# A change to a kernel

A Trainium2 kernel in raw Bass. Each change is traced through the code before it is run; then its result is given, and at the end why.

## The inputs

From the reference program:

~~~python
D_MODEL = 1024
BATCH = 1
SEQ = 1024
DEPTH = 1
DEC_BATCH = 8
DEC_SEQ = 1
PAST_LEN = 2048
PAGE_SIZE = 128
HEADS_A = 16
KV_HEADS_A = 4
GROUP_A = HEADS_A // KV_HEADS_A
HEAD_DIM_A = D_MODEL // HEADS_A
WINDOW = 128
HEADS_B = 4
DK_B = D_MODEL // 2 // HEADS_B
DV_B = D_MODEL // HEADS_B
GATE_RANK = 16
GATE_TEMP = 16.0
GLA_CHUNK = 64
PEER_HEADS = 8
N_KEYS = 128
N_EXPERTS = N_KEYS * N_KEYS
PEER_TOPK = 16
PEER_DKEY = 256
PEER_DHALF = PEER_DKEY // 2
PEER_BLOCK = 256
EPS = 1e-6
COLS = (HEADS_A * HEAD_DIM_A, KV_HEADS_A * HEAD_DIM_A, KV_HEADS_A * HEAD_DIM_A,
        HEADS_B * DK_B, HEADS_B * DK_B, HEADS_B * DV_B, HEADS_B * DV_B,
        GATE_RANK, D_MODEL, D_MODEL)
IN_COLS = sum(COLS)
kernel_name = "hybrid_swa_gla_peer_step"
_drawn_inputs = setup_inputs
def setup_inputs(seed: int = 0) -> dict:
    key = jax.random.key(seed)
    ks = jax.random.split(key, 20)
    f32 = jnp.float32
    nrm = lambda k, shape, scale: jax.random.normal(k, shape, f32) * scale
    return {
        "x_prompt": nrm(ks[0], (BATCH, SEQ, D_MODEL), 1.0),
        "x_sample": nrm(ks[1], (DEC_BATCH, DEC_SEQ, D_MODEL), 1.0),
        "cache_k_win": nrm(ks[2], (DEPTH, DEC_BATCH, WINDOW, KV_HEADS_A, HEAD_DIM_A), 1.0),
        "cache_v_win": nrm(ks[3], (DEPTH, DEC_BATCH, WINDOW, KV_HEADS_A, HEAD_DIM_A), 1.0),
        "state_gla": nrm(ks[4], (DEPTH, DEC_BATCH, HEADS_B, DK_B, DV_B), 1.0),
        "norm1_g": 1.0 + nrm(ks[5], (DEPTH, D_MODEL), 0.05),
        "w_in": nrm(ks[6], (DEPTH, D_MODEL, IN_COLS), D_MODEL ** -0.5),
        "w_gla_gate": nrm(ks[7], (DEPTH, GATE_RANK, HEADS_B * DK_B), GATE_RANK ** -0.5),
        "b_gla_gate": nrm(ks[8], (DEPTH, HEADS_B * DK_B), 0.1),
        "attn_sinks": nrm(ks[9], (DEPTH, HEADS_A), 0.5),
        "gla_norm_g": 1.0 + nrm(ks[10], (DEPTH, DV_B), 0.05),
        "w_out": nrm(ks[11], (DEPTH, D_MODEL, D_MODEL), D_MODEL ** -0.5),
        "norm2_g": 1.0 + nrm(ks[12], (DEPTH, D_MODEL), 0.05),
        "peer_wq": nrm(ks[13], (DEPTH, D_MODEL, PEER_HEADS * PEER_DKEY), D_MODEL ** -0.5),
        "peer_subkeys": nrm(ks[14], (DEPTH, PEER_HEADS, 2, N_KEYS, PEER_DHALF), PEER_DHALF ** -0.5),
        "peer_u": nrm(ks[15], (DEPTH, N_EXPERTS, D_MODEL), D_MODEL ** -0.5),
        "peer_v": nrm(ks[16], (DEPTH, N_EXPERTS, D_MODEL), 0.5),
        "final_norm_g": 1.0 + nrm(ks[17], (D_MODEL,), 0.05),
    }
def setup_inputs(seed=0):
    import zlib
    import numpy as np
    out = dict(_drawn_inputs(seed))
    spreads = {}
    factors = {}
    for name, (base, spread) in spreads.items():
        noise = np.random.default_rng([zlib.crc32(name.encode()), seed]).standard_normal(out[name].shape)
        drawn = base * np.exp(spread * noise) if base else spread * noise
        out[name] = __import__('jax').numpy.asarray(drawn.astype(out[name].dtype))
    for name, factor in factors.items():
        out[name] = (out[name] * factor).astype(out[name].dtype)
    return out
~~~

## The kernel

This version passes the check below. Parts that the changes do not touch are left out, as marked.

~~~python
import numpy as np
import concourse.bass as bass
from concourse import mybir
from contextlib import ExitStack
P = 128
D = 1024
KC = D // P
SEQ = 1024
NS = 8
TILES = SEQ // P
CH = (2, 2, 2, 2)
NCH = len(CH)
TM = max(CH)
SC = 2
ST = TM
FIRST = [sum(CH[:c]) for c in range(NCH)]
CM = TM * P
HA, KVH, HD, W = 16, 4, 64, 128
HB, DK, DV = 4, 128, 256
# ... lines 20 to 22 left out
PH, NK, TOPK = 8, 128, 16
PAIRS = PH * TOPK
NEAR = 4
CANDS = NEAR * TOPK + (TOPK - NEAR) * NEAR
HC = 2 * PH
# ... lines 28 to 35 left out
FMB = 19
N_OUT = 7
C_ID, C_DIST, C_RESET, C_MASK = 0, 128, 384, 512
C_IOTA = C_MASK + 8 * 128
# ... lines 40 to 44 left out
GROUP = 16
DIAGS = 4
XS = FIRST[SC] + CH[SC] - 1
# ... lines 48 to 53 stand in the diff
SEG_QUAD = [sum(SEG_ITEMS[:i]) // 2 for i in range(len(SEGS))]
QU = sum(SEG_ITEMS) // 2
QUADS = QU + LAG + TAIL
ITEMS = [(i, k) for i, n in enumerate(SEG_ITEMS) for k in range(n)]
SEG_OF = {s: i for i, s in enumerate(SEGS)}
# ... lines 59 to 74 left out
        for kind, at in (("u", q), ("v", q - LAG)):
# ... lines 76 to 99 left out
class Signal:
    def __init__(self, sem, keys):
        self.sem, self.keys, self.n = sem, {k: i + 1 for i, k in enumerate(keys)}, 0
    def at(self, key):
        return self.keys[key]
    def did(self, key):
        self.n += 1
        assert self.keys[key] == self.n, (key, self.keys[key], self.n)
        return 1
# ... lines 109 to 117 left out
def mixer_order(c):
    NQ = 4 * CH[c]
    at, A, B = [("at", n) for n in range(NQ + 2)], [("factors", n) for n in range(len(gla_units(c)))], [("gla", n) for n in range(len(gla_units(c)))]
    if c == SC:
        at = [at[0]] + [x for n in range(1, NQ + 2) for x in (at[n], ("sat", n - 1))]
    if c or CH[c] != 2:
        return at + [("between", 0), ("gate", 0), ("gate", 1)] + [x for pair in zip(A, B) for x in pair]
    return [("gate", 0), at[0], at[1], ("gate", 1), at[2], A[0], at[3], B[0], at[4], A[1], at[5], B[1], at[6], A[2], at[7], B[2],
            A[3], at[8], B[3], at[9]] + [("ga", u) for u in range(4)] + [("between", 0)]
def together(c):
    return ("between", 0) == mixer_order(c)[-1]
def stages(c):
# ... lines 130 to 149 stand in the diff
        out[k] = lo + (hi - lo) * done // total
        done += w
# ... lines 152 to 166 stand in the diff
        debt += r
        rows.append(max(0, min(2, int(debt + 0.5))))
        debt -= rows[-1]
# ... lines 170 to 176 left out
    kind, u = UNITS[i]
# ... lines 178 to 184 left out
def psum_jobs():
    jobs = []
    for c in range(NCH):
        NQ = 4 * CH[c]
        tm = lambda kind, u, eng: [((kind, c, u, p[0]), eng) for p in pair_jobs(c)]
        for t, _ in tiles_of(c):
# ... lines 191 to 194 left out
        for what, n in mixer_order(c):
# ... lines 196 to 215 left out
            if what == "gla":
                h, t0, nt = gla_units(c)[n]
# ... lines 218 to 233 left out
        for kind in ("rb", "gb"):
            for u in range(4):
                jobs += tm(kind, u, "act")
        for t, _ in tiles_of(c):
            jobs += [(("uT", c, t, g), "act") for g in range(2)]
        for u in range(4):
            jobs += tm("wo", u, "dve")
        for t, _ in tiles_of(c):
            jobs += [(("n2T", c, t, g), "act") for g in range(2)]
# ... lines 243 to 248 stand in the diff
def build(nc, a, o):
    fp32, u32, bf16 = mybir.dt.float32, mybir.dt.uint32, mybir.dt.bfloat16
    ALU, ACT, AX = mybir.AluOpType, mybir.ActivationFunctionType, mybir.AxisListType
    SL = slopes()
    ctx = ExitStack()
    with ctx:
        def sb(name, shape, dt=fp32):
            return ctx.enter_context(nc.sbuf_tensor(name, shape, dt))
        def sem(name):
            return ctx.enter_context(nc.semaphore(name))
# ... lines 259 to 262 left out
        arena = sb("arena", [P, max(8 * CM + 2048, 4096 + 256)])
        kaT = sb("kaT", [P, 2, P + CM])
        va = sb("va", [P, 1 + TM, KVH * HD])
        qbT = sb("qbT", [P, HB, CM])
        kbT = sb("kbT", [P, HB, CM])
        bTb = sb("bTb", [P, max(HB * CM, 2048)])
# ... lines 269 to 275 left out
        val = sb("val", [P, 1 + TM, HC, TOPK])
        idx = sb("idx", [P, 1 + TM, HC, TOPK], u32)
        eidx = sb("eidx", [P, 2, TM, PAIRS], u32)
        gate = sb("gate", [P, 2, TM, PAIRS])
        gateS = sb("gateS", [NS, PAIRS])
        eidS = sb("eidS", [NS, PAIRS])
# ... lines 282 to 308 left out
        gs = sb("gs", [P, PH])
# ... lines 310 to 326 left out
        iota = cst[:, C_IOTA:C_IOTA + TOPK]
# ... lines 328 to 347 left out
        qh = arena[:, 0:2 * CM].rearrange("p (n t) -> p n t", n=2)
        tmp = arena[:, 2 * CM:3 * CM].rearrange("p (t n) -> p t n", n=NK)
# ... lines 350 to 353 left out
        keysT = bTb[:, 0:2048].rearrange("p (q n) -> p q n", q=HC)
        Pb = Pbb[:, :].rearrange("p (n i s) -> p n i s", n=2, i=4)
        vS = bTb[:, 0:2048].rearrange("p (b c) -> p b c", b=NS)
        sig = Pbb[:, D:2 * D].rearrange("p (n i c) -> p n i c", n=2, i=2)
        onehot = Pbb[:, :].rearrange("p (h k j) -> p h k j", h=PH, k=TOPK)
        g2b = Pbb[:, D:2 * D]
        kwin = qz[:, :, :, :].rearrange("p h a b -> p (h a b)")
# ... lines 361 to 366 stand in the diff
        vsum = ctx.enter_context(nc.psum_tensor("vsum", [P, D], fp32))
        jobs = psum_jobs()
        full = Signal(sem("full"), [k for k, _ in jobs])
        evac = {e: Signal(sem(f"evac_{e}"), [k for k, who in jobs if who == e]) for e in ("act", "dve", "sat")}
# ... lines 371 to 374 left out
        def room(pe, key):
            n = number[key] - BANKS
            if n >= 0:
                before = jobs[n][0]
                pe.wait_ge(evac[owner[before]].sem, evac[owner[before]].at(before))
            return B(key)
        def emptied(eng, key):
            eng.wait_ge(evac[owner[key]].sem, evac[owner[key]].at(key))
        def filled(eng, key):
            eng.wait_ge(full.sem, full.at(key))
# ... lines 385 to 390 stand in the diff
        d_w = [sem(f"d_w{i}") for i in range(WR)]
        d_kv = sem("d_kv")
        d_vS = sem("d_vS")
# ... lines 394 to 396 left out
        d_hs = sem("d_hs")
# ... lines 398 to 400 left out
        STORES = [1 + (c == SC) for c in CC]
        stored = lambda c: 16 * sum(STORES[:c + 1])
        init = sem("init")
        ss1 = Signal(sem("ss1"), [(c, i) for c in CC for i in range(2)])
        n_tok = Signal(sem("n_tok"), both)
        nq = [(c, n) for c in CC for n in range(4 * CH[c])]
        nm_ready = Signal(sem("nm_ready"), nq)
        p_ready = Signal(sem("p_ready"), nq)
        smx = Signal(sem("smx"), ["nm", "p"])
        smp = Signal(sem("smp"), ["p"])
        y_ready = Signal(sem("y_ready"), [*CC])
        t_ready = Signal(sem("t_ready"), [*CC])
# ... lines 413 to 415 left out
        d_ready = Signal(sem("d_ready"), gk)
        e_ready = Signal(sem("e_ready"), gk)
        k_ready = Signal(sem("k_ready"), gk)
        sc_ready = Signal(sem("sc_ready"), [(c, n, j) for c, n in gk for j in range(gla_units(c)[n][2])])
# ... lines 420 to 425 stand in the diff
        gate_used = {k: i for i, k in enumerate(gates_k)}
        sig_ready = Signal(sem("sig_ready"), gates_k)
        sig_used = Signal(sem("sig_used"), gates_k)
        u_ready = Signal(sem("u_ready"), [*CC])
        ssO = Signal(sem("ssO"), [*CC])
# ... lines 431 to 439 stand in the diff
        slot_used = [sem(f"slot_used{r}") for r in range(RING)]
        d_n2 = [sem(f"d_n2{i}") for i in range(2)]
        d_h = [sem(f"d_h{i}") for i in range(2)]
# ... lines 443 to 464 left out
        def pool_quad(pool, q):
            rows = [("u", 2 * q + j) for j in range(2)] if q < QU else []
            if 0 <= q - LAG < QU:
                rows += [("v", 2 * (q - LAG) + j) for j in range(2)]
# ... lines 469 to 475 stand in the diff
                        pool.wait_ge(picked.sem, picked.at(tile_at(SEGS[i])))
                if SEGS[i] == "S":
                    at = ixS[:, k:k + 1]
# ... lines 479 to 483 left out
                pool.indirect_dma_start(out=ring[r], out_offset=None, in_=a["u"] if kind == "u" else a["v"],
                                        in_offset=bass.IndirectOffsetOnAxis(ap=at, axis=0)).then_inc(gathered[r], 16)
        def pool_program(pool):
# ... lines 487 to 496 left out
            pool.sem_inc(init, 1)
# ... lines 498 to 527 left out
        def sp_program(sp):
            quad = [0]
            def quads(to):
                while quad[0] < to:
                    sp_quad(sp, quad[0])
                    quad[0] += 1
# ... lines 534 to 542 left out
            for c in CC:
                NG = len(gla_units(c))
                for i, (kind, u) in enumerate(UNITS):
# ... lines 546 to 587 left out
                    if (kind, u) == ("rb", 1):
                        sp.wait_ge(e_ready.sem, e_ready.at((c, NG - 1)))
                        sp.dma_start(keysT, a["keysT"]).then_inc(d_keys, 16)
                    if (kind, u) == ("rb", 1) and c == NCH - 1:
                        sp.wait_ge(outs.sem, outs.at("state"))
                        sp.dma_start(o["kp"], kwin).then_inc(d_out, 16)
                        sp.dma_start(o["vp"], va[:, CH[c], :]).then_inc(d_out, 16)
                        sp.dma_start(o["sp"].rearrange("h p d -> p h d"), state[:, :, :]).then_inc(d_out, 16)
                    if (kind, u) == ("wo", 0):
# ... lines 597 to 600 left out
                        if c == SC:
                            sp.dma_start(vog[0:NS, ST, :], a["xs"]).then_inc(d_r[c], 16)
                        sp.dma_start(g2b, a["g2"].partition_broadcast(P)).then_inc(d_g2, 16)
                    if (kind, u) == ("wq", 1):
# ... lines 605 to 607 left out
                        sp.dma_start(o["h"][rows, :].rearrange("(t p) d -> p t d", p=P), vog[:, 0:CH[c], :]).then_inc(d_hs, 16)
                        if c == SC:
                            sp.dma_start(o["h"][SEQ:SEQ + NS, :], vog[0:NS, ST, :]).then_inc(d_hs, 16)
                        quads(MARKS[c][("n2", 1)])
                        sp.wait_ge(n2_all.sem, n2_all.at(c))
                        sp.dma_start(o["n2"][rows, :].rearrange("(t p) d -> p t d", p=P), oa[:, 0:CH[c], :]).then_inc(d_ns, 16)
                        if c == SC:
                            sp.dma_start(o["n2"][SEQ:SEQ + NS, :], oa[0:NS, ST, :]).then_inc(d_ns, 16)
                    if (kind, u) == ("wq", 2) and c + 1 < NCH:
# ... lines 617 to 623 stand in the diff
            for i in range(S0):
                sp.wait_ge(d_st[i], 16 * (NS // S0))
            sp.wait_ge(d_out, 16 * N_OUT)
        def pe_quad(pe, q):
            if not 0 <= q - LAG < QU:
                return
            mm = nc.tensor.matmul
# ... lines 631 to 653 left out
        def pe_sample_attention(pe, i):
            mm, tr = nc.tensor.matmul, nc.tensor.transpose
            if i == 0:
                pe.wait_ge(knew, 1)
                ps = room(pe, ("sS",))
                for half in range(2):
                    lo = half * 64
# ... lines 661 to 690 left out
        def pe_sample_gla(pe, beside):
            mm, tr = nc.tensor.matmul, nc.tensor.transpose
# ... lines 693 to 713 left out
        def pe_program(pe):
            mm, tr = nc.tensor.matmul, nc.tensor.transpose
            quad = [0]
            def quads(to):
                while quad[0] < to:
                    pe_quad(pe, quad[0])
                    quad[0] += 1
# ... lines 721 to 724 left out
            def token_major(c, kind, u, p):
# ... lines 726 to 729 left out
                for i in range(n):
                    lo = CH[c] * P if R == NS else (p0 + i) * P
                    for k in range(KC):
                        last = mm(ps[0:R, i * UC:(i + 1) * UC], nT[:, k, lo:lo + R], w[:, k, :], start=(k == 0), stop=(k == KC - 1))
                last.then_inc(full.sem, full.did(key))
# ... lines 735 to 738 left out
            def turn(key, t, R, g):
# ... lines 740 to 743 left out
                last.then_inc(full.sem, full.did(key))
            pe.wait_ge(d_cst, 48)
            for c in CC:
                CT, NQ = CH[c] * P, 4 * CH[c]
# ... lines 748 to 755 stand in the diff
                    for g in range(2):
                        turn(("nT", c, t, g), t, R, g)
                for t, R in tiles_of(c):
                    emptied(pe, ("nT", c, t, 1))
                for b in range(FMB):
# ... lines 761 to 768 left out
                    last.then_inc(full.sem, full.did(("fm", c, b)))
# ... lines 770 to 772 left out
                def attention(n):
                    beside("at", n, 0)
                    if n < NQ:
                        t, q = n // 4, n % 4
                        Q, half = q // 2, q % 2
                        lo = half * 64
                        for g in range(2):
# ... lines 780 to 783 left out
                            last.then_inc(full.sem, full.did(("S", c, n, g)))
# ... lines 785 to 826 left out
                            .then_inc(full.sem, full.did(("gate", c, h)))
# ... lines 828 to 831 left out
                        last.then_inc(full.sem, full.did(("gateS",)))
                before = []
                def recurrence(n):
                    h, t0, nt = gla_units(c)[n]
# ... lines 836 to 908 left out
                for q in range(HC + 1):
                    beside("q", q)
                    if q < HC:
# ... lines 912 to 914 left out
                        for k in range(KC):
                            last = mm(ps[:, 0:wide], w[:, k, (q % 2) * P:(q % 2 + 1) * P], nT[:, k, 0:wide], start=(k == 0), stop=(k == KC - 1))
                        last.then_inc(full.sem, full.did(("q", c, q)))
                    if q >= 1:
# ... lines 919 to 934 stand in the diff
            A = nc.scalar.activation
            for m, at in GROUP_QUAD.items():
                if at + 1 == q:
# ... lines 938 to 941 left out
                    A(ag[:, m % 2, 0:width], dg[:, m % 2, 0:width], ACT.Gelu).then_inc(gelu_done, 1)
            for x in (2 * (q + 1 - LAG), 2 * (q + 1 - LAG) + 1):
# ... lines 944 to 950 left out
                A(diag[:, n % DIAGS, :], ident, ACT.Copy, scale=wgt[:, m % 2, k % GROUP:k % GROUP + 1]).then_inc(diag_ready, 1)
            for i, s in enumerate(SEGS):
                if SEG_QUAD[i] + SEG_ITEMS[i] // 2 + LAG + 1 == q:
# ... lines 954 to 957 left out
                    A(fs[0:R, i % 2, 1:2], fs[0:R, i % 2, 0:1], ACT.Sqrt, scale=1.0 / D, bias=epst[0:R, 0:1]).then_inc(y_rms, 1)
        def act_program(act):
            A = nc.scalar.activation
            quad = [0]
            def quads(to):
                while quad[0] < to:
                    act_quad(act, quad[0])
                    quad[0] += 1
            def copy(dst, key, src, scale=1.0):
                A(dst, src, ACT.Copy, scale=scale).then_inc(evac["act"].sem, evac["act"].did(key))
            def norm_stats(c, i, src):
# ... lines 969 to 971 left out
                A(rs1[:, :], st1[:, :], ACT.Sqrt, scale=1.0 / D, bias=epst[:, 0:1]).then_inc(ss1.sem, ss1.did((c, i)))
            def evac_turn(kind, c, g, t, R):
                key = (kind, c, t, g)
                ps = filled(act, key)
                lo = CH[c] * P if R == NS else t * P
                copy(nT[:, 4 * g:4 * g + 4, lo:lo + R], key, ps[:, 0:4 * R].rearrange("p (k r) -> p k r", k=4))
            def sigmoid(kind, c, u, p):
# ... lines 979 to 982 left out
                if s >= 2:
                    act.wait_ge(sig_used.sem, sig_used.at(gates_k[s - 2]))
                A(sig[0:R, s % 2, 0:n, :], ps[0:R, 0:n * UC].rearrange("p (i c) -> p i c", i=n), ACT.Silu if kind == "rb" else ACT.Sigmoid)\
# ... lines 986 to 1003 stand in the diff
                for b in range(FMB):
                    beside("fm", b)
                    if c and b == 12:
# ... lines 1007 to 1087 left out
                def decays(n):
                    h, t0, nt = units[n]
# ... lines 1090 to 1096 left out
                def recurrence(n):
                    h, t0, nt = units[n]
# ... lines 1099 to 1133 left out
                if c == SC:
                    act.drain()
                    for b in range(NS):
# ... lines 1137 to 1141 left out
                        act.sem_inc(s0a.sem, s0a.did(b))
# ... lines 1143 to 1151 left out
                A(rsO[:, :, :], stO[:, :, :], ACT.Sqrt, scale=1.0 / DV, bias=epst[:, 0:1]).then_inc(ssO.sem, ssO.did(c))
# ... lines 1153 to 1166 left out
                    for g in range(2):
                        evac_turn("n2T", c, g, t, R)
                for q in range(HC):
# ... lines 1170 to 1179 stand in the diff
            for t, R in tiles_of(NCH - 1)[1:]:
                quads(MARKS[NCH - 1][("rt", 11)] + 6)
                route_exp(NCH - 1, t, R)
            quads(QUADS)
        def dve_quad(dve, q):
            v = nc.vector
            TT, STT = v.tensor_tensor, v.scalar_tensor_tensor
# ... lines 1187 to 1195 left out
            for m, at in GROUP_QUAD.items():
                if at + 2 == q:
                    i, k = ITEMS[2 * at + 1]
                    dve.wait_ge(gelu_done, m + 1)
                    if SEGS[i] == "S":
                        TT(wzS[:, 0::NS + 1], ag[:, m % 2, 0:NS], gT[:, :], ALU.mult).then_inc(wgt_ready, 1)
                    else:
                        c, t = tile_at(SEGS[i])
                        lo = k - GROUP + 1
# ... lines 1205 to 1207 left out
                        TT(wgt[:, m % 2, :], ag[:, m % 2, :], gate[:, c % 2, t, lo:lo + GROUP], ALU.mult).then_inc(wgt_ready, 1)
            for i, s in enumerate(SEGS):
                R = NS if s == "S" else P
                y = acc[0:R, i % 2, :]
                if SEG_QUAD[i] + SEG_ITEMS[i] // 2 + LAG == q:
# ... lines 1213 to 1217 left out
                    TT(y, vsum[0:R, :], y, ALU.add).then_inc(y_sum, 1)
                if SEG_QUAD[i] + SEG_ITEMS[i] // 2 + LAG + 3 == q:
# ... lines 1220 to 1223 left out
                    STT(y, y, f, gfb[0:R, :], ALU.mult, ALU.mult).then_inc(y_out, 1)
            for x in (2 * (q - LAG), 2 * (q - LAG) + 1):
# ... lines 1226 to 1231 left out
                else:
                    row_used(dve, ("v", DVE_ROWS[i][before - 1]))
                dve.wait_ge(wgt_ready, m + 1)
# ... lines 1235 to 1274 stand in the diff
            v.tensor_single_scalar(piu[:, 0], posu, 4, ALU.logical_shift_right)
            v.tensor_single_scalar(piu[:, 1], posu, 2, ALU.logical_shift_right)
            v.tensor_single_scalar(piu[:, 2], posu, TOPK - NEAR, ALU.bitwise_and)
            v.tensor_single_scalar(piu[:, 3], posu, NEAR - 1, ALU.bitwise_and)
# ... lines 1279 to 1281 left out
            v.scalar_tensor_tensor(pij[:, 0], pif[:, 1], float(NEAR - TOPK), pif[:, 0], ALU.add, ALU.max)
            v.scalar_tensor_tensor(pij[:, 1], pif[:, 0], float(NEAR), pif[:, 2], ALU.is_lt, ALU.mult)
            dve.drain()
            TT(pij[:, 1], pij[:, 1], pif[:, 3], ALU.add)
# ... lines 1286 to 1316 stand in the diff
            TT, TS, STT = v.tensor_tensor, v.tensor_scalar, v.scalar_tensor_tensor
            done = lambda x, key: x.then_inc(evac["sat"].sem, evac["sat"].did(key))
            if i == 1:
                ps = filled(dve, ("sS",))
                done(TS(SsT, ps[:, 0:P], HD ** -0.5, None, ALU.mult), ("sS",))
            if i == 3:
# ... lines 1323 to 1329 left out
                TT(smS[:, 2:3], smS[:, 1:2], nsinkP[:, :], ALU.subtract).then_inc(smx.sem, smx.did("nm"))
            if i == 4:
# ... lines 1332 to 1336 left out
                TS(Ps, Ps, smS[:, 5:6], None, ALU.mult).then_inc(smx.sem, smx.did("p"))
# ... lines 1338 to 1348 left out
        def dve_sample_gla(dve, beside, gate_a):
# ... lines 1350 to 1354 left out
            dve.sem_inc(outs.sem, outs.did("kSn"))
            for b in range(NS + 1):
# ... lines 1357 to 1359 left out
                if b < NS:
# ... lines 1361 to 1370 left out
                    dve.sem_inc(s0n.sem, s0n.did(b))
                if b:
                    for g in range(2):
# ... lines 1374 to 1376 left out
                        done(v.tensor_copy(x, ps[0:NS, :]) if b == 1 else v.tensor_tensor(x, x, ps[0:NS, :], ALU.add), key)
                    dve.drain()
            v.tensor_copy(vog[0:NS, ST, :], ogS).then_inc(og_ready, 1)
# ... lines 1380 to 1393 stand in the diff
            dve.drain()
            for t in range(n):
                v.max_index(at(idx, t, 8), at(val, t, 8), room_[0:R, t, :])
            dve.drain()
        def dve_program(dve):
            v = nc.vector
            TT, TS, STT = v.tensor_tensor, v.tensor_scalar, v.scalar_tensor_tensor
            done = lambda x, key: x.then_inc(evac["dve"].sem, evac["dve"].did(key))
            quad = [0]
            def quads(to):
                while quad[0] < to:
                    dve_quad(dve, quad[0])
                    quad[0] += 1
# ... lines 1407 to 1410 left out
            TS(nsink[:, :], nsink[:, :], -1.0, None, ALU.mult)
            TS(nsinkP[:, :], nsinkP[:, :], -1.0, None, ALU.mult)
            for c in CC:
                CT, NQ, units = CH[c] * P, 4 * CH[c], gla_units(c)
# ... lines 1415 to 1422 stand in the diff
                dve.drain()
                for t, R in tiles_of(c):
                    TS(oa[0:R, t, :], oa[0:R, t, :], rs1[0:R, t:t + 1], None, ALU.mult).then_inc(n_tok.sem, n_tok.did((c, t)))
                beside("norm", 1)
                for t, R in tiles_of(c):
                    lo = CT if R == NS else t * P
                    for g in range(2):
                        key = ("nT", c, t, g)
                        ps = filled(dve, key)
                        gain = g1c[:, 4 * g:4 * g + 4].rearrange("p (k o) -> p k o", o=1).broadcast_to((P, 4, R))
                        done(TT(nT[:, 4 * g:4 * g + 4, lo:lo + R], ps[:, 0:4 * R].rearrange("p (k r) -> p k r", k=4), gain, ALU.mult), key)
                if c:
# ... lines 1435 to 1441 stand in the diff
                    for t, R in tiles_of(c - 1)[1:]:
                        gates(dve, c - 1, t, R)
                    dve.sem_inc(routed.sem, routed.did(c - 1))
                beside("va", 0)
# ... lines 1446 to 1455 left out
                def attention(n):
                    beside("at", n, 0)
                    if n < NQ:
                        t, q, s = n // 4, n % 4, n % 4
                        for g in range(2):
                            key = ("S", c, n, g)
                            ps = filled(dve, key)
                            if g == 0 and n >= 2:
                                dve.wait_ge(full.sem, full.at(("PT", c, n - 2, 1)))
# ... lines 1465 to 1534 left out
                def differences(n):
                    h, t0, nt = units[n]
# ... lines 1537 to 1557 left out
                def factors(n):
                    h, t0, nt = units[n]
# ... lines 1560 to 1570 left out
                def recurrence(n):
                    h, t0, nt = units[n]
# ... lines 1573 to 1632 left out
                for u in range(4):
                    beside(*(("gb", u + 1) if u < 3 else ("mg", 0)))
                    for p0, n, R in pair_jobs(c):
# ... lines 1636 to 1639 left out
                        TT(x, x, sig[0:R, gate_used[key] % 2, 0:n, :], ALU.mult).then_inc(sig_used.sem, sig_used.did(key))
# ... lines 1641 to 1643 left out
                dve.sem_inc(u_ready.sem, u_ready.did(c))
# ... lines 1645 to 1653 left out
                dve.sem_inc(h_ready.sem, h_ready.did(c))
# ... lines 1655 to 1660 left out
                for t, R in tiles_of(c):
                    STT(oa[0:R, t, :], vog[0:R, t, :], rs1[0:R, t:t + 1], g2b[0:R, :], ALU.mult, ALU.mult)\
                        .then_inc(n2_ready.sem, n2_ready.did((c, t)))
                dve.drain()
                dve.sem_inc(n2_all.sem, n2_all.did(c))
# ... lines 1666 to 1672 stand in the diff
                        key = ("sR", g)
                        best(dve, filled(dve, key), 4, NS, ST, 4 * g, key, tmpS)
                dve.wait_ge(d_hs, stored(c))
                steps = [0]
# ... lines 1677 to 1683 left out
            for t, R in tiles_of(NCH - 1)[1:]:
                late = [base]
# ... lines 1686 to 1691 left out
            dve.sem_inc(routed.sem, routed.did(NCH - 1))
# ... lines 1693 to 1695 left out
        def _(sp):
            sp_program(sp)
        @block.gpsimd
        def _(pool):
            pool_program(pool)
        @block.tensor
        def _(pe):
            pe_program(pe)
        @block.scalar
        def _(act):
            act_program(act)
        @block.vector
        def _(dve):
# ... lines 1709 to 1713 left out
    at = HA * HD
# ... lines 1715 to 1731 left out
    for kind, u in UNITS:
# ... lines 1733 to 1758 left out
~~~

## The check

Each version is built for the chip and then run in the instruction-level simulator with its race detector on. The run must end, and the outputs must be finite and agree with the reference within bounds. A version can fail by a data race, a semaphore race, a deadlock, NaN or inf, wrong values, a read of memory that it has not written, or a refusal by the build. The simulator fills memory that was never written with NaN and refuses most reads of bytes that still belong to an earlier tile. The race detector takes semaphore waits and drains, with what follows from them, as order. Queue order serves between TensorE's matmuls and transposes, except in the row-tile case below; on another engine it does not order a compute instruction's write after an earlier compute instruction's read, whatever the distance. It also counts as data races, when nothing orders them, two engines on one PSUM bank and 32-partition quadrant, reads included; two matmuls from different row tiles of one tiling mode into one bank and quadrant; and two Pool instructions in which different Q7 cores both read or both write the same 16 partitions, the cores being counted from each operand's start partition. A wait on an engine's compute instruction covers its earlier compute instructions. Most reads of SBUF or PSUM bytes last written under another tensor's name are refused, padding included.

## Change 1, to the kernel above

~~~diff
--- before.py
+++ after.py
@@ -48,6 +48,9 @@
 MARGIN = 8
 GAPS = 9
 S0 = 4
+HP = 2
+PARTS = PH // HP
+EARLY = 20
 TAIL = 6
 SEGS = list(range(XS + 1)) + ["S"] + list(range(XS + 1, TILES))
 SEG_ITEMS = [NS if s == "S" else PAIRS for s in SEGS]
@@ -130,20 +133,26 @@
     s = c == SC
     tokens = lambda w: w + 6 * s
     out = [(("norm", i), 12) for i in range(2)]
-    out += [(("fm", b), 13 if c == SC + 1 else 10) for b in range(FMB)] + [(("va", 0), tokens(10))]
+    out += [(("fm", b), 13 if c in (1, SC + 1) else 10) for b in range(FMB)] + [(("va", 0), tokens(10))]
     out += [(("at", n, i), (tokens(10) if i == 0 and n % CH[c] == 0 else 10) + 3 * s) for n in range(4 * CH[c] + 2) for i in range(2)]
     out += [(("gate", i), 13) for i in range(3)]
     out += [(("gla", n, i), tokens(10) if i == 4 and ga_after(c, n) is not None else 10) for n in range(len(gla_units(c))) for i in range(6)]
     out += [(("sgla", b), 14) for b in range(NS + 1)] if s else []
     out += [(("rb", u), tokens(13)) for u in range(4)] + [(("gb", u), tokens(13)) for u in range(4)] + [(("mg", 0), 10)]
     out += [(("wo", u), tokens(13)) for u in range(4)] + [(("n2", i), 10) for i in range(2)]
+    if c == 0:
+        for q in range(HC + 1):
+            out += [(("q", q), 4)] + ([(("rp", q // 4 - 1, i), 4) for i in range(3)] if q and q % 4 == 0 else [])
+        return out
     out += [(("q", q), 12) for q in range(HC + 1)] + ([(("sr", g), 18) for g in range(4)] if s else [])
     out += [(("rt", i), 9) for i in range(12)]
     return out
 def marks(c):
     if c == 0:
-        return {k: 0 for k, _ in stages(c)}
-    lo = 0 if c == 1 else SEG_QUAD[SEG_OF[FIRST[c - 1]]] - MARGIN
+        late = [k for k, _ in stages(c)]
+        late = late[late.index(("rp", 0, 2)) + 1:]
+        return {k: 1 + (EARLY - 1) * late.index(k) // len(late) if k in late else 0 for k, _ in stages(c)}
+    lo = EARLY if c == 1 else SEG_QUAD[SEG_OF[FIRST[c - 1]]] - MARGIN
     hi = SEG_QUAD[SEG_OF[FIRST[c]]] - MARGIN
     total, done, out = sum(w for _, w in stages(c)), 0, {}
     for k, w in stages(c):
@@ -152,15 +161,15 @@
     return out
 MARKS = [marks(c) for c in range(NCH)]
 BY_PE = {"norm": 2.0, "fm": 0.8, "va": 0.8, "at": 1.0, "gate": 2.0, "gla": 1.45, "sgla": 1.3, "rb": 0.0, "gb": 0.0, "mg": 0.0,
-         "wo": 0.0, "n2": 0.5, "q": 1.2, "sr": 2.0, "rt": 2.0}
+         "wo": 0.0, "n2": 0.5, "q": 1.2, "sr": 2.0, "rt": 2.0, "rp": 2.0}
 def rows_by_pe():
     rate = [1.0] * QUADS
-    for c in range(1, NCH):
+    for c in range(NCH):
         last = None
         for (key, _) in stages(c):
             if last:
                 for q in range(MARKS[c][last], MARKS[c][key]):
-                    rate[q] = BY_PE[last[0]]
+                    rate[q] = BY_PE[last[0]] if c else 2.0
             last = key
     rows, debt = [], 0.0
     for r in rate:
@@ -243,6 +252,7 @@
         for q in range(HC + 1):
             jobs += [(("q", c, q), "act")] if q < HC else []
             jobs += [(("s", c, q - 1), "dve")] if q >= 1 else []
+            jobs += [(("s1", c, q - 1), "act")] if q >= 1 and c == 0 else []
         if c == SC:
             jobs += [(("sR", g), "dve") for g in range(4)]
     return jobs
@@ -361,6 +371,9 @@
         by_head = lambda x: x.rearrange("p (h k) -> p h k", h=PH)
         cand, cand2 = (by_head(vgb[:, i * PH * CANDS:(i + 1) * PH * CANDS]) for i in range(2))
         small = bTb[:, 0:1920]
+        small0 = arena[:, 3 * CM:3 * CM + 480]
+        late_s = arena[:, 2304:2304 + HC * NK].rearrange("p (q n) -> p q n", q=HC)
+        late_tmp = bTb[:, 1920:2048].rearrange("p (t n) -> p t n", t=1)
         ring = [ringb[:, r * D:(r + 1) * D] for r in range(RING)]
         BANKS = 6
         bank = [ctx.enter_context(nc.psum_tensor(f"bank{i}", [P, 512], fp32)) for i in range(BANKS)]
@@ -385,6 +398,7 @@
             return B(key)
         CC = range(NCH)
         both = [(c, t) for c in CC for t, _ in tiles_of(c)]
+        routes = [(0, 0, part) for part in range(PARTS)] + both[1:]
         d_cst, d_par = sem("d_cst"), sem("d_par")
         d_x = [sem(f"d_x{c}") for c in CC]
         d_r = [sem(f"d_r{c}") for c in CC]
@@ -420,6 +434,7 @@
         s0a = Signal(sem("s0a"), range(NS))
         s0n = Signal(sem("s0n"), range(NS))
         og_ready = sem("og_ready")
+        late_ready = sem("late_ready")
         fmz = sem("fmz")
         knew = sem("knew")
         gates_k = [(k, c, u, p[0]) for c in CC for k in ("ga", "rb", "gb") for u in range(4) for p in pair_jobs(c)]
@@ -431,9 +446,9 @@
         h_ready = Signal(sem("h_ready"), [*CC])
         n2_ready = Signal(sem("n2_ready"), both)
         n2_all = Signal(sem("n2_all"), [*CC])
-        sv_ready = Signal(sem("sv_ready"), both)
-        ex_ready = Signal(sem("ex_ready"), both)
-        picked = Signal(sem("picked"), both)
+        sv_ready = Signal(sem("sv_ready"), routes)
+        ex_ready = Signal(sem("ex_ready"), routes)
+        picked = Signal(sem("picked"), routes)
         routed = Signal(sem("routed"), [*CC])
         outs = Signal(sem("outs"), ["kSn", "kwin", "state"])
         gathered = [sem(f"gathered{r}") for r in range(RING)]
@@ -469,7 +484,9 @@
             for kind, x in rows:
                 i, k = ITEMS[x]
                 r, n = PLACE[(kind, x)]
-                if kind == "u" and k == 0:
+                if kind == "u" and i == 0 and k % (HP * TOPK) == 0:
+                    pool.wait_ge(picked.sem, picked.at((0, 0, k // (HP * TOPK))))
+                elif kind == "u" and k == 0:
                     if SEGS[i] == "S":
                         pool.wait_ge(eT_done, 1)
                     else:
@@ -617,7 +634,9 @@
                         sp.wait_ge(d_ns, stored(c))
                         sp.wait_ge(full.sem, full.at(("n2T", c, tiles_of(c)[-1][0], 1)))
                         load_x(c + 1)
-                quads(MARKS[c][("rt", 0)])
+                        if c == 0:
+                            quads(1)
+                quads(MARKS[c][("rt", 0)] if c else EARLY)
             quads(QUADS)
             for i in range(2):
                 sp.wait_ge(d_y[i], 16 * len(SEGS[i::2]))
@@ -748,8 +767,7 @@
                 wide = CT + (NS if c == SC else 0)
                 _, _, E, Qd, E0, _ = recurrence_room(c)
                 def beside(*point):
-                    if c:
-                        quads(MARKS[c][point])
+                    quads(MARKS[c][point])
                 beside("norm", 0)
                 for t, R in tiles_of(c):
                     pe.wait_ge(n_tok.sem, n_tok.at((c, t)))
@@ -919,16 +937,19 @@
                         m = q - 1
                         emptied(pe, ("q", c, m))
                         ps = room(pe, ("s", c, m))
-                        for t in range(CH[c]):
+                        for t in range(CH[c] if c else 1):
                             last = mm(ps[:, t * P:(t + 1) * P], qh[:, m % 2, t * P:(t + 1) * P], keysT[:, m, :], start=True, stop=True)
                         last.then_inc(full.sem, full.did(("s", c, m)))
+                        if c == 0:
+                            mm(room(pe, ("s1", c, m))[:, 0:P], qh[:, m % 2, P:2 * P], keysT[:, m, :], start=True, stop=True)\
+                                .then_inc(full.sem, full.did(("s1", c, m)))
                 if c == SC:
                     for g in range(4):
                         ps = room(pe, ("sR", g))
                         for i in range(4):
                             last = mm(ps[0:NS, i * P:(i + 1) * P], qSs[:, 4 * g + i, :], keysT[:, 4 * g + i, :], start=True, stop=True)
                         last.then_inc(full.sem, full.did(("sR", g)))
-                for i in range(12):
+                for i in range(12 if c else 0):
                     beside("rt", i)
             quads(QUADS)
         def act_quad(act, q):
@@ -986,18 +1007,19 @@
                     .then_inc(sig_ready.sem, sig_ready.did(key))
                 act.wait_ge(sig_ready.sem, sig_ready.at(key))
                 act.sem_inc(evac["act"].sem, evac["act"].did(key))
-            def route_exp(c, t, R):
-                act.wait_ge(sv_ready.sem, sv_ready.at((c, t)))
+            def route_exp(c, t, R, part=None):
+                key = (c, t) if part is None else (c, t, part)
+                act.wait_ge(sv_ready.sem, sv_ready.at(key))
                 x = gateS[:, :] if R == NS else gate[:, c % 2, t, :]
-                A(x, x, ACT.Exp).then_inc(ex_ready.sem, ex_ready.did((c, t)))
+                x = x if part is None else x[:, part * HP * TOPK:(part + 1) * HP * TOPK]
+                A(x, x, ACT.Exp).then_inc(ex_ready.sem, ex_ready.did(key))
             act.wait_ge(init, 1)
             for c in CC:
                 CT, NQ, units = CH[c] * P, 4 * CH[c], gla_units(c)
                 NG = len(units)
                 Y, Tt, E, _, E0, _ = recurrence_room(c)
                 def beside(*point):
-                    if c:
-                        quads(MARKS[c][point])
+                    quads(MARKS[c][point])
                 beside("norm", 0)
                 act.wait_ge(d_x[c], 32 if c == SC else 16)
                 norm_stats(c, 0, oa)
@@ -1170,10 +1192,22 @@
                     beside("q", q)
                     ps = filled(act, ("q", c, q))
                     if q >= 2:
-                        act.wait_ge(full.sem, full.at(("s", c, q - 2)))
+                        act.wait_ge(full.sem, full.at(("s" if c else "s1", c, q - 2)))
                     if c == SC:
                         A(qSs[:, q, :], ps[:, CT:CT + NS], ACT.Copy)
                     copy(qh[:, q % 2, 0:CT], ("q", c, q), ps[:, 0:CT])
+                    if c == 0 and q:
+                        copy(late_s[:, q - 1, :], ("s1", c, q - 1), filled(act, ("s1", c, q - 1))[:, 0:P])
+                        if q % 4 == 0:
+                            beside("rp", q // 4 - 1, 2)
+                            route_exp(c, 0, P, q // 4 - 1)
+                if c == 0:
+                    beside("rp", PARTS - 1, 2)
+                    copy(late_s[:, HC - 1, :], ("s1", c, HC - 1), filled(act, ("s1", c, HC - 1))[:, 0:P])
+                    route_exp(c, 0, P, PARTS - 1)
+                    act.drain()
+                    act.sem_inc(late_ready, 1)
+                    continue
                 for i in range(12):
                     beside("rt", i)
                 route_exp(c, 0, P)
@@ -1235,40 +1269,44 @@
                 r = row_here(dve, ("v", x))
                 STT(acc[:, i % 2, :], ring[r], wgt[:, m % 2, k % GROUP:k % GROUP + 1], acc[:, i % 2, :], ALU.mult, ALU.add)\
                     .then_inc(slot_used[r], 1)
-        def route_tile(dve, c, t, R, gap):
+        def route_tile(dve, c, t, R, gap, part=None):
             v = nc.vector
             TT = v.tensor_tensor
-            cut = lambda lo, n: small[0:R, lo:lo + n]
-            some = lambda lo, n: cut(lo, n * PAIRS).rearrange("p (a h k) -> p a h k", a=n, h=PH)
-            xf = cut(0, HC * TOPK).rearrange("p (q k) -> p q k", q=HC)
-            piu, pif, pij, e01 = some(256, 4).bitcast(u32), some(768, 4), some(1280, 2), some(1536, 2)
-            posu = by_head(cut(1792, PAIRS).bitcast(u32))
-            vv = val[0:R, t, :, :].rearrange("p (h c) k -> p h c k", c=2)
-            sv = by_head(gateS[0:R, :] if R == NS else gate[:, c % 2, t, :])
-            cd, cd2, oh = cand[0:R, :, :], cand2[0:R, :, :], onehot[0:R]
-            v.tensor_copy(xf, idx[0:R, t, :, :])
+            key = (c, t) if part is None else (c, t, part)
+            h0, n_h = (0, PH) if part is None else (part * HP, HP)
+            n_p, heads = n_h * TOPK, slice(h0, h0 + n_h)
+            scratch = small if part is None else small0
+            cut = lambda lo, n: scratch[0:R, lo * n_p:(lo + n) * n_p]
+            some = lambda lo, n: cut(lo, n).rearrange("p (a h k) -> p a h k", a=n, h=n_h)
+            xf = cut(0, 2).rearrange("p (q k) -> p q k", q=2 * n_h)
+            piu, pif, pij, e01 = some(2, 4).bitcast(u32), some(6, 4), some(10, 2), some(12, 2)
+            posu = cut(14, 1).bitcast(u32).rearrange("p (h k) -> p h k", h=n_h)
+            vv = val[0:R, t, 2 * h0:2 * (h0 + n_h), :].rearrange("p (h c) k -> p h c k", c=2)
+            sv = by_head(gateS[0:R, :] if R == NS else gate[:, c % 2, t, :])[:, heads, :]
+            cd, cd2, oh = cand[0:R, 0:n_h, :], cand2[0:R, 0:n_h, :], onehot[0:R, 0:n_h]
+            v.tensor_copy(xf, idx[0:R, t, 2 * h0:2 * (h0 + n_h), :])
             for lo, hi, js, at in ((0, NEAR, TOPK, 0), (NEAR, TOPK, NEAR, NEAR * TOPK)):
                 n = hi - lo
                 TT(cd[:, :, at:at + n * js].rearrange("p h (i j) -> p h i j", i=n),
-                   vv[:, :, 0, lo:hi].rearrange("p h (k o) -> p h k o", o=1).broadcast_to((R, PH, n, js)),
-                   vv[:, :, 1:2, 0:js].broadcast_to((R, PH, n, js)), ALU.add)
+                   vv[:, :, 0, lo:hi].rearrange("p h (k o) -> p h k o", o=1).broadcast_to((R, n_h, n, js)),
+                   vv[:, :, 1:2, 0:js].broadcast_to((R, n_h, n, js)), ALU.add)
             dve.drain()
-            for h in range(PH):
+            for h in range(n_h):
                 v.max(sv[:, h, 0:8], cd[:, h, :])
             dve.drain()
             gap()
-            for h in range(PH):
+            for h in range(n_h):
                 v.max_index(posu[:, h, 0:8], sv[:, h, 0:8], cd[:, h, :])
             gap()
-            for h in range(PH):
+            for h in range(n_h):
                 v.match_replace(cd2[:, h, :], sv[:, h, 0:8], cd[:, h, :], -3.0e38)
             dve.drain()
             gap()
-            for h in range(PH):
+            for h in range(n_h):
                 v.max(sv[:, h, 8:16], cd2[:, h, :])
             dve.drain()
             gap()
-            for h in range(PH):
+            for h in range(n_h):
                 v.max_index(posu[:, h, 8:16], sv[:, h, 8:16], cd2[:, h, :])
             dve.drain()
             gap()
@@ -1286,31 +1324,32 @@
             x2 = xf.rearrange("p (h c) k -> p h c k", c=2)
             for half in range(2):
                 dve.drain()
-                TT(oh, iota[0:R, :].rearrange("p (a b k) -> p a b k", a=1, b=1).broadcast_to((R, PH, TOPK, TOPK)),
-                   pij[:, half].rearrange("p h (k o) -> p h k o", o=1).broadcast_to((R, PH, TOPK, TOPK)), ALU.is_equal)
+                TT(oh, iota[0:R, :].rearrange("p (a b k) -> p a b k", a=1, b=1).broadcast_to((R, n_h, TOPK, TOPK)),
+                   pij[:, half].rearrange("p h (k o) -> p h k o", o=1).broadcast_to((R, n_h, TOPK, TOPK)), ALU.is_equal)
                 dve.drain()
                 gap()
-                TT(oh, oh, x2[:, :, half:half + 1, :].broadcast_to((R, PH, TOPK, TOPK)), ALU.mult)
+                TT(oh, oh, x2[:, :, half:half + 1, :].broadcast_to((R, n_h, TOPK, TOPK)), ALU.mult)
                 dve.drain()
                 gap()
                 v.tensor_reduce(e01[:, half], oh, axis=AX.X, op=ALU.add)
             dve.drain()
             e = lambda i: e01[:, i].rearrange("p h k -> p (h k)")
-            dst = eidS[0:R, :] if R == NS else eidx[:, c % 2, t, :]
-            v.scalar_tensor_tensor(dst, e(0), float(NK), e(1), ALU.mult, ALU.add).then_inc(picked.sem, picked.did((c, t)))
-            TT(cd[:, :, 0:TOPK], sv, sv[:, :, 0:1].broadcast_to((R, PH, TOPK)), ALU.subtract)
+            dst = eidS[0:R, :] if R == NS else eidx[:, c % 2, t, h0 * TOPK:(h0 + n_h) * TOPK]
+            v.scalar_tensor_tensor(dst, e(0), float(NK), e(1), ALU.mult, ALU.add).then_inc(picked.sem, picked.did(key))
+            TT(cd[:, :, 0:TOPK], sv, sv[:, :, 0:1].broadcast_to((R, n_h, TOPK)), ALU.subtract)
             dve.drain()
-            v.tensor_copy(sv, cd[:, :, 0:TOPK]).then_inc(sv_ready.sem, sv_ready.did((c, t)))
+            v.tensor_copy(sv, cd[:, :, 0:TOPK]).then_inc(sv_ready.sem, sv_ready.did(key))
             dve.drain()
-        def gates(dve, c, t, R):
+        def gates(dve, c, t, R, part=None):
             v = nc.vector
-            dve.wait_ge(ex_ready.sem, ex_ready.at((c, t)))
-            sv = by_head(gateS[0:R, :] if R == NS else gate[:, c % 2, t, :])
-            v.tensor_reduce(gs[0:R, :], sv, axis=AX.X, op=ALU.add)
+            h0, n_h = (0, PH) if part is None else (part * HP, HP)
+            dve.wait_ge(ex_ready.sem, ex_ready.at((c, t) if part is None else (c, t, part)))
+            sv = by_head(gateS[0:R, :] if R == NS else gate[:, c % 2, t, :])[:, h0:h0 + n_h, :]
+            v.tensor_reduce(gs[0:R, 0:n_h], sv, axis=AX.X, op=ALU.add)
             dve.drain()
-            v.reciprocal(gs[0:R, :], gs[0:R, :])
+            v.reciprocal(gs[0:R, 0:n_h], gs[0:R, 0:n_h])
             dve.drain()
-            v.tensor_tensor(sv, sv, gs[0:R, :].rearrange("p (h o) -> p h o", o=1).broadcast_to((R, PH, TOPK)), ALU.mult)
+            v.tensor_tensor(sv, sv, gs[0:R, 0:n_h].rearrange("p (h o) -> p h o", o=1).broadcast_to((R, n_h, TOPK)), ALU.mult)
             dve.drain()
         def dve_sample_attention(dve, i):
             v = nc.vector
@@ -1380,14 +1419,15 @@
         def best(dve, ps, n, R, t0, q, key, room_):
             v = nc.vector
             src = lambda t: ps[0:R, t * P:(t + 1) * P]
-            at = lambda buf, t, lo: (buf[0:R, t0, q + t, lo:lo + 8] if t0 == ST else buf[0:R, t, q, lo:lo + 8])
+            at = lambda buf, t, lo: (buf[0:R, t0, q + t, lo:lo + 8] if t0 == ST else buf[0:R, t0 + t, q, lo:lo + 8])
             for t in range(n):
                 v.max(at(val, t, 0), src(t))
             dve.drain()
             for t in range(n):
                 v.max_index(at(idx, t, 0), at(val, t, 0), src(t))
                 last = v.match_replace(room_[0:R, t, :], at(val, t, 0), src(t), -3.0e38)
-            last.then_inc(evac["dve"].sem, evac["dve"].did(key))
+            if key:
+                last.then_inc(evac["dve"].sem, evac["dve"].did(key))
             dve.drain()
             for t in range(n):
                 v.max(at(val, t, 8), room_[0:R, t, :])
@@ -1415,8 +1455,7 @@
                 NG = len(units)
                 Y, Tt, E, Qd, E0, M1 = recurrence_room(c)
                 def beside(*point):
-                    if c:
-                        quads(MARKS[c][point])
+                    quads(MARKS[c][point])
                 beside("norm", 0)
                 dve.wait_ge(ss1.sem, ss1.at((c, 0)))
                 v.reciprocal(rs1[:, :], rs1[:, :])
@@ -1435,7 +1474,13 @@
                     at, late = [0], tiles_of(c - 1)[1:]
                     def gap():
                         at[0] += 1
-                        beside("fm", 1 + 11 * at[0] // (GAPS * len(late)))
+                        beside("fm", 1 + 11 * at[0] // (GAPS * len(late) + (HC // 2 if c == 1 else 0)))
+                    if c == 1:
+                        dve.wait_ge(late_ready, 1)
+                        for q in range(HC):
+                            best(dve, late_s[:, q, :], 1, P, 1, q, None, late_tmp)
+                            if q % 2:
+                                gap()
                     for t, R in late:
                         route_tile(dve, c - 1, t, R, gap)
                     beside("fm", 14)
@@ -1666,7 +1711,19 @@
                 for q in range(HC):
                     beside("q", q + 1)
                     key = ("s", c, q)
-                    best(dve, filled(dve, key), CH[c], P, 0, q, key, tmp)
+                    best(dve, filled(dve, key), CH[c] if c else 1, P, 0, q, key, tmp)
+                    if c == 0 and q % 4 == 3:
+                        part, steps = q // 4, [0]
+                        if part == 0:
+                            dve.wait_ge(d_hs, stored(0))
+                        def gap_part():
+                            if steps[0] in (0, 3, 5):
+                                beside("rp", part, min(2, steps[0] // 2))
+                            steps[0] += 1
+                        route_tile(dve, 0, 0, P, gap_part, part)
+                        gates(dve, 0, 0, P, part)
+                if c == 0:
+                    continue
                 if c == SC:
                     for g in range(4):
                         beside("sr", g)
~~~

### Trace

1. The diff in order, with no judgement yet.
   - Constants: `HP=2`, `PARTS=4`, `EARLY=20`.
   - `stages`/`marks`: chunk 0 gets `rp` points and marks up to 19; chunk 1 starts at 20.
   - `rows_by_pe` covers chunk 0, rate 2.0.
   - `psum_jobs`: new `s1` job, owner act, chunk 0 only.
   - Views: `small0`, `late_s` in `arena`; `late_tmp` in `bTb`.
   - `routes` keys for `sv_ready`, `ex_ready`, `picked`; new semaphore `late_ready`.
   - Pool waits for a part of tile 0 every 32 items.
   - SP: `quads(1)` at wq 2, `quads(EARLY)` at the end of chunk 0.
   - PE: split score matmuls; no `rt` loop in chunk 0.
   - ACT: `s1` copies, partial exponentials, `late_ready`, `continue`.
   - DVE: `route_tile`/`gates` by part, `best` with `t0`, late `best` calls in chunk 1.

2. Space and shapes. CM = 256, so `arena` has max(4096, 4352) = 4352 columns. `qh` is 0:512, `tmp` 512:768, `small0` 768:1248, `late_s` 2304:4352. They are disjoint and end exactly at the edge. With `n_h=2`, `n_p=32`, the scratch pieces are xf 0:64, piu 64:192, pif 192:320, pij 320:384, e01 384:448, posu 448:480. That is 480 columns. With `n_h=8` the offsets are 0, 256, 768, 1280, 1536, 1792, as before. `late_tmp` is `bTb` 1920:2048, beside `small` 0:1920.

3. Marks of chunk 0. After `("rp",0,2)` come q5 to q16 (12) and three parts' `rp` (9), 21 keys. q5 gives 1, q8 gives 3, rp(1,·) gives 4, 5, 6, q9 gives 7, q12 gives 10, rp(2,·) gives 10, 11, 12, q16 gives 16, rp(3,·) gives 17, 18, 19. They are monotone and below 20. Chunk 1 starts at 20.

4. Does Pool wait for a part that DVE can only pick after a quad that needs it? Part p is first needed at item 32p, quad 16p: 0, 16, 32, 48. DVE picks part 0 at quad count 0, part 1 at 6, part 2 at 12, part 3 at 19. Each pick comes before its quad. Tile (0,1) is needed at quad 64. Chunk 1's marks run from 20 to 120, and fm 14 lies in roughly the first seventh, well below 64. `routes` has (0,0,0..3), then (0,1) and on, which is the order DVE issues them in.

5. PSUM ring. PE order at q is q, s(q-1), s1(q-1), equal to the job order. ACT evacuates q, then s1(q-1), also the job order. For the first part: q4's predecessor six jobs back is q2; s3's is s1, `("s",0,1)`; s1_3's is `("s1",0,1)`. All are emptied before DVE enters part 0. At the tail, s15 looks back to q14 and `("s1",0,15)` to `("s",0,13)`, both released. ACT and DVE read different banks.

6. Can DVE in `gates` part 0 and ACT block each other? DVE waits for `ex_ready`. ACT reaches `route_exp` at q = 4 after `filled(q4)` and `filled(s1_3)`, which come from PE's iteration 4 without DVE's part. ACT first runs quads to rp(p,2); DVE runs the same quads through `gap_part` calls 0, 3 and 5 of nine before `sv_ready`. For p = 3, ACT runs 19 quads before its last s1 copy, while PE has already issued s1_15 and goes on to quads 20. PE may pause inside quad 12 in iteration 13, but nothing ACT needs for part 2 lies behind that pause. No cycle is printed.

7. `qh` reuse: ACT waits for `("s1",c,q-2)`, the later matmul of the two readers, so both are covered. `tmp` is written at t = 0 only in chunk 0 and is read behind drains.

8. `keysT` fills `bTb` 0:2048, which overlaps `small`. Part routing uses `small0`, so PE's later reads of the keys are untouched. `late_tmp` and `small` are first written after `dve.wait_ge(late_ready, 1)`. ACT raises that after `filled(s1, 15)` and `act.drain()`, so PE has finished with `keysT`. This closes the overlap.

9. `late_s`: ACT writes 16 rows, drains, increments; DVE waits and reads `[0:128, 0:128]` of each row. `best` with t0 = 1 writes `val[:,1,q]`, `idx[:,1,q]`; ST = 2, so the sample branch is not taken. `key` None skips the evacuation signal. The rows end in a drain before the next match_replace. Does anything overwrite columns 2304 and up in chunk 1 first? DVE's own later writes follow the read. The destinations of ACT's norm square and of the fm copies are left out; the arena size suggests 8·CM for the q blocks, ending at 2048, below 2304. No printed line writes there.

10. `small0` against chunk 1's ACT writes: ACT waited for `sv_ready` part 3, whose increment follows the last scratch reads and a drain. `qh` is covered by `filled(s1,15)`.

11. Partial views while the quads run. Pool reads `eidx` columns of parts already picked while DVE writes others, 32 columns apart. The weight groups are 16 wide, one head each, and group 2p starts at 32p, already normalised. `onehot` takes `Pbb` 0:512 and `cand` takes two heads of `vgb`. Each part ends in a drain, so rewrites follow their reads. `gs` likewise.

12. Late gap arithmetic: 8 gaps from `best` plus 9 from routing is 17; the divisor is 9 + 8 = 17, so the last point is fm 12. The key exists and precedes fm 14. `("rt",·)` keys are gone in chunk 0; SP uses `EARLY`, PE loops zero times, ACT and DVE `continue`.

13. SP's `quads(1)` comes after the `d_ns` wait, so n2 in DRAM has landed. `("n2",1)` is still 0 in chunk 0, so the h and n2 stores are not held by quads. DVE's `d_hs` wait moved into part 0 and precedes the first routing. The body of `sp_quad` is left out; whether it needs `d_hs` at quad 0 cannot be seen. In the passing code DVE ran quads 0 to 15 before `routed(0)` too, so of these no quad may rest on it.

14. Operands: ACT reads PSUM and writes fp32 SBUF; DVE max over 128 SBUF columns is legal, and n_h = 2 only narrows patterns. The forecast is a pass. The riskiest access is DVE's chunk 1 read of `late_s` with writes to `late_tmp`, closed by `dve.wait_ge(late_ready, 1)`. The remaining doubt is a hidden writer of the upper arena or a hidden DRAM read in SP's quad 0.

Verdict before the run: it passes the check (chance of passing: 73 in 100).

### Result

The version passed the check. It also gave the right result on a Trainium2 chip.

## Why change 1 passed

A near version deadlocked:

~~~text
DeadlockException: Deadlock detected!
simulate(): machine quiescent with 9 timeline(s) still parked — deadlock:
  Core 0: ACT waits for DVE, DVE waits for ACT.
  Core 0: ACT is stuck at I-16863 (Activation, kernel.py:1015): sv_ready (Sem159) is 3 and must be >= 4. DVE I-20842 (TensorCopy, kernel.py:1339) would add 1, but comes 35 instructions after I-20807, where DVE is stuck; 8 more instructions would add to it.
  Core 0: DVE is stuck at I-20807 (TensorTensor, kernel.py:1240): gelu_done (Sem195) is 1 and must be >= 2. ACT I-16873 (Activation, kernel.py:963) would add 1, but comes 7 instructions after I-16863, where ACT is stuck; 63 more instructions would add to it.
[cut]
~~~

From that version to this one:

~~~diff
--- before.py
+++ after.py
@@ -1200,6 +1200,8 @@
                         copy(late_s[:, q - 1, :], ("s1", c, q - 1), filled(act, ("s1", c, q - 1))[:, 0:P])
                         if q % 4 == 0:
+                            beside("rp", q // 4 - 1, 2)
                             route_exp(c, 0, P, q // 4 - 1)
                 if c == 0:
+                    beside("rp", PARTS - 1, 2)
                     copy(late_s[:, HC - 1, :], ("s1", c, HC - 1), filled(act, ("s1", c, HC - 1))[:, 0:P])
                     route_exp(c, 0, P, PARTS - 1)
~~~

The tightest place is part 3 of tile 0's routing. DVE runs quads inside `route_tile`, before it signals `sv_ready`: the `gap_part` calls 0, 3 and 5 take it to 17, 18 and 19 quads. ACT's last point before that, `("q", 15)`, gives only 15. `beside("rp", PARTS - 1, 2)` brings ACT to 19 before `route_exp(c, 0, P, PARTS - 1)` waits.

The near version lacks that line. Its message shows `sv_ready` at 3, so parts 0 to 2 are done and ACT waits for the fourth. DVE waits for `gelu_done` 2, the second weight group. Two items make a quad and `GROUP` is 16, so that group likely ends at quad 15. ACT then does its Gelu in quad 16 (`at + 1 == q`) and DVE waits for it in quad 17 (`at + 2 == q`), which `("rp", 3, 1)` = 18 includes. ACT's Gelu stands 7 instructions behind its own wait: a cycle.

The rule comes from the code and the message: each engine is in order, so ACT must issue every quad that DVE needs before ACT waits for DVE's routing. By the marks, the message's cycle needs only the second added line. The other, for parts 0 to 2, has no run without it alone: not run.

The trace in hindsight. The forecast was right. Step 6 decided it: it puts ACT's quads to `rp(p,2)` before `sv_ready` and 19 quads before the last s1 copy, though it names no `gelu_done` wait. Step 4's "roughly the first seventh" is off: with four gla units, weight 206 of 1258 precedes fm 14, about a sixth, mark 36, still below 64. The marks of step 3, the ring predecessors of step 5 and the gap count of step 12 recount correctly. Step 9 rested on left-out ACT destinations and on the arena's size. Step 13 rested on the left-out `sp_quad`, and its claim that "no quad may rest on it" is inference. The pass settles both doubts for the simulator, and the correct chip result agrees.

To carry over. When two engines interleave a shared quad schedule with a handshake, compare their quad counts at each wait: the engine waiting for the handshake must already have issued every quad that its partner waits for before signalling.
